# A change to a kernel

A Trainium2 kernel in raw Bass for eight cores. Each change is traced through the code before it is run; then its result is given, and at the end why.

## The inputs

From the reference program:

~~~python
D_MODEL = 1024
BATCH = 8
SEQ = 2048
DEPTH = 1
N_MEM = 256
CONV_DIM = 512
CONV_WIDTH = 31
N_HEADS = 8
N_KV_HEADS = 2
HEAD_DIM = 64
WINDOW = 128
BLOCK = 128
N_MEM_HEADS = 4
MEM_HEAD_DIM = 128
N_BUCKETS = 32
MAX_DISTANCE = 128
N_BRANCHES = 3
D_FF = int(math.ceil(8 * D_MODEL / 3 / 256)) * 256
DEEPNORM_ALPHA = (2 * DEPTH) ** 0.25
DEEPNORM_BETA = (8 * DEPTH) ** -0.25
LN_EPS = 1e-5
NEG_INF = -1e30
ATTN_Q_DIM = N_HEADS * HEAD_DIM
KV_DIM = N_KV_HEADS * HEAD_DIM
MEM_DIM = N_MEM_HEADS * MEM_HEAD_DIM
IN_WIDTHS = (2 * CONV_DIM, ATTN_Q_DIM, KV_DIM, KV_DIM, MEM_DIM, N_BRANCHES * D_MODEL)
IN_DIM = sum(IN_WIDTHS)
kernel_name = "hybrid_conv_window_gqa_memory_encoder"
def setup_inputs(seed: int = 0) -> dict:
    key = jax.random.key(seed)
    ks = jax.random.split(key, 24)
    f32 = jnp.float32
    L = DEPTH
    def nrm(k, shape, scale):
        return jax.random.normal(k, shape, f32) * scale
    beta = DEEPNORM_BETA
    return {
        "x": nrm(ks[0], (BATCH, SEQ, D_MODEL), 1.0),
        "mem": nrm(ks[1], (BATCH, N_MEM, D_MODEL), 1.0),
        "rel_bias": nrm(ks[2], (N_BUCKETS, N_HEADS), 0.5),
        "w_in": nrm(ks[3], (L, D_MODEL, IN_DIM), D_MODEL ** -0.5),
        "b_gate": nrm(ks[4], (L, N_BRANCHES * D_MODEL), 0.1),
        "conv_dw_w": nrm(ks[5], (L, CONV_WIDTH, CONV_DIM), CONV_WIDTH ** -0.5),
        "conv_dw_b": nrm(ks[6], (L, CONV_DIM), 0.02),
        "conv_ln_g": 1.0 + nrm(ks[7], (L, CONV_DIM), 0.02),
        "conv_ln_b": nrm(ks[8], (L, CONV_DIM), 0.02),
        "w_conv_out": nrm(ks[9], (L, CONV_DIM, D_MODEL), beta * CONV_DIM ** -0.5),
        "attn_sink": nrm(ks[10], (L, N_HEADS), 0.5),
        "w_attn_out": nrm(ks[11], (L, ATTN_Q_DIM, D_MODEL), beta * ATTN_Q_DIM ** -0.5),
        "w_mem_kv": nrm(ks[12], (L, D_MODEL, 2 * MEM_DIM), D_MODEL ** -0.5),
        "w_mem_out": nrm(ks[13], (L, MEM_DIM, D_MODEL), beta * MEM_DIM ** -0.5),
        "w_o": nrm(ks[14], (L, D_MODEL, D_MODEL), beta * D_MODEL ** -0.5),
        "ln1_g": 1.0 + nrm(ks[15], (L, D_MODEL), 0.02),
        "ln1_b": nrm(ks[16], (L, D_MODEL), 0.02),
        "w_ffn_in": nrm(ks[17], (L, D_MODEL, 2 * D_FF), D_MODEL ** -0.5),
        "w_ffn_out": nrm(ks[18], (L, D_FF, D_MODEL), beta * D_FF ** -0.5),
        "ln2_g": 1.0 + nrm(ks[19], (L, D_MODEL), 0.02),
        "ln2_b": nrm(ks[20], (L, D_MODEL), 0.02),
    }
~~~

## The kernel

This version passes the check below. Parts that the changes do not touch are left out, as marked.

~~~python
import math
import numpy as np
import concourse.bass as bass
import concourse.mybir as mybir
from concourse.bass_utils import run_bass_kernel_spmd
F32 = mybir.dt.float32
BF16 = mybir.dt.bfloat16
ALU = mybir.AluOpType
AF = mybir.ActivationFunctionType
D = 1024
T = 2048
NMEM = 256
IN_DIM = 5376
DFF = 2816
ALPHA = 2.0 ** 0.25
LN_EPS = 1e-5
KB = 1024
def _flat(deps):
    out = []
    for d in deps:
        if d is None:
            continue
        if isinstance(d, list):
            out.extend(_flat(d))
        elif isinstance(d, tuple) and len(d) > 0 and (d[0] == "E" or not isinstance(d[0], (tuple, list))):
            out.append(d)
        else:
            out.extend(_flat(d))
    return out
class Eng:
    def __init__(self, nc, eng, name, plan):
        self.nc, self.eng, self.name = nc, eng, name
        self.sem = nc.alloc_semaphore("sem_" + name)
        self.v = 0
        self.real = 0
        self.vmap = {}
        self.seen = {}
        self.plan = plan
        self.needed = set()
    def wait(self, deps):
        for tok in _flat(deps):
            if tok[0] == "E":
                _, src, v = tok
                k = id(src)
                if self.seen.get(k, 0) >= v:
                    continue
                self.seen[k] = v
                src.needed.add(v)
                if self.plan is not None:
                    self.eng.wait_ge(src.sem, src.vmap[v])
            else:
                sem, val = tok
                k = id(sem)
                if self.seen.get(k, 0) >= val:
                    continue
                self.eng.wait_ge(sem, val)
                self.seen[k] = val
    def run(self, fn, deps=(), inc=True):
        self.wait(deps)
        ins = fn()
        if inc:
            self.v += 1
            if self.plan is None or self.v in self.plan[self.name]:
                ins.then_inc(self.sem, 1)
                self.real += 1
                self.vmap[self.v] = self.real
            return ("E", self, self.v)
        return None
    def tok(self):
        return ("E", self, self.v)
class Slot:
    def __init__(self, nc, name):
        self.sem = nc.alloc_semaphore("dq_" + name)
        self.count = 0
    def tok(self):
        return (self.sem, self.count)
ORDER = (
    "wawawaawwawaaaawaawawwtamwawamtwwcmwaawuamcwtwcwawcmawcmmamcwawawcautwccamcuaacutwtwawmacmamwuwac"
    "cwcacwamccawwatwctwwacaagwaucwwacccaogmaggggcmoagacawgmccamtamgagcwoumcucwwcatwumcgacaawgcwmcaucc"
    "awkwacatmacaaakwwaawacctcwkwcacmctwacckaawaamwamcwkaummuaccmacktuawaamwacckcaaaawkaacatwbmauwmaam"
    "taauauaaaaaaaa"
)
def build_nc():
    plan = _build(None)[1]
    return _build(plan)[0]
def _build(plan):
    nc = bass.Bass("TRN2", target_bir_lowering=False)
    def din(name, shape):
        return nc.dram_tensor(name, list(shape), F32, kind="ExternalInput").ap()
    x_d = din("x", [T, D])
    xt_d = din("xt", [128, 4, 8, 512])
    memt_d = din("memt", [128, 8, NMEM])
    rbp_d = din("rbp", [32, 8])
    sinkp_d = din("sinkp", [1, 8])
    onehot_d = din("onehot", [32, 512])
    relvalid_d = din("relvalid", [1, 512])
    bgate_d = din("bgate", [128, 24])
    dwsc_d = din("dwsc", [128, 128])
    cvec_d = din("cvec", [128, 12])
    w_glu_d = din("w_glu", [128, 4, 2, 8, 128])
    w_q_d = din("w_q", [128, 8, 512])
# ... lines 102 to 104 left out
    w_g_d = din("w_g", [128, 4, 3, 8, 256])
    w_out_d = din("w_out", [128, 4, 3, 4, 256])
    w_o_d = din("w_o", [128, 8, D])
    w_f1_d = din("w_f1", [22, 128, 4, 4, 128])
# ... lines 109 to 111 left out
    out_d = nc.dram_tensor("out", [T, D], F32, kind="ExternalOutput").ap()
    gexp_d = nc.dram_tensor("gexp_scratch", [8, 512], BF16, kind="Internal")
    u_d = nc.dram_tensor("u_scratch", [128, 4, T + 48], BF16, kind="Internal")
    w1b_d = nc.dram_tensor("w1_bf16_cache", [22, 128, 4, 4, 128], BF16, kind="Internal").ap()
    y_d = nc.dram_tensor("y_scratch", [T, D], F32, kind="Internal").ap()
    pe = Eng(nc, nc.tensor, "pe", plan)
    act = Eng(nc, nc.scalar, "act", plan)
    dve = Eng(nc, nc.vector, "dve", plan)
    pool = Eng(nc, nc.gpsimd, "pool", plan)
    sp = Eng(nc, nc.sync, "sp", plan)
    engines = [pe, act, dve, pool, sp]
    _slot_n = [0]
    def new_slot(name="s"):
        _slot_n[0] += 1
        return Slot(nc, f"{name}{_slot_n[0]}")
    def dma(e, out, in_, slot, deps=()):
        e.wait(deps)
        e.eng.dma_start(out=out, in_=in_).then_inc(slot.sem, 16)
        slot.count += 16
        return slot.tok()
    ARENA = nc.alloc_sbuf_tensor("arena", [128, int(203.75 * KB) // 2], BF16)
    def V(kb, shape, dt=BF16, p0=0):
# ... lines 134 to 141 left out
        if len(shape) >= 3:
            names = "abcdefg"[:len(shape) - 1]
            pat = "p (" + " ".join(names) + ") -> p " + " ".join(names)
            a = a.rearrange(pat, **{nm: shape[i + 1] for i, nm in enumerate(names[:-1])})
        return a
    ident_bf = nc.alloc_sbuf_tensor("ident_bf", [128, 128], BF16)
    ident_f = nc.alloc_sbuf_tensor("ident_f", [128, 128], F32)
    ones_bf = nc.alloc_sbuf_tensor("ones_bf", [128, 128], BF16)
    bgate = nc.alloc_sbuf_tensor("bgate_sb", [128, 24], F32)
    dwsc = nc.alloc_sbuf_tensor("dwsc_sb", [128, 128], F32)
    ident4 = nc.alloc_sbuf_tensor("ident4", [128, 32], F32)
    cvec = nc.alloc_sbuf_tensor("cvec_sb", [128, 12], F32)
    esink8 = nc.alloc_sbuf_tensor("esink8", [128, 8], F32)
    rb33 = nc.alloc_sbuf_tensor("rb33", [32, 8], F32)
    stt = nc.alloc_sbuf_tensor("stt", [128, 4, 4], F32)
    mvt = nc.alloc_sbuf_tensor("mvt", [128, 4, 4], F32)
    hsum = nc.alloc_sbuf_tensor("hsum", [128, 2, 16], F32)
    eps_t = nc.alloc_sbuf_tensor("eps_t", [128, 3], F32)
    rs16 = nc.alloc_sbuf_tensor("rs16", [128, 32], F32)
    dnt = nc.alloc_sbuf_tensor("dnt", [128, 2, 8], F32)
    rdt = nc.alloc_sbuf_tensor("rdt", [128, 2, 8], F32)
    cst_s = nc.alloc_sbuf_tensor("cst_s", [128, 4, 8], F32)
    ps = nc.alloc_psum_tensor("ps", [128, 8, 512], F32)
    psb = ps[:].bitcast(BF16)
    class Banks:
        def __init__(self):
            self.free = [[] for _ in range(8)]
            self.busy = [False] * 8
            self.split = True
            self.pairs = [0, 2]
            self.singles = [4, 5, 6, 7]
            self.ptr = 0
        def _take(self, b, n):
            deps = []
            for i in range(n):
                assert not self.busy[b + i]
                self.busy[b + i] = True
                deps += self.free[b + i]
                self.free[b + i] = []
            return b, deps
        def alloc(self, n=1):
            if self.split:
                return self._take((self.pairs if n == 2 else self.singles).pop(0), n)
            if n == 2 and self.ptr % 2:
                self.ptr = (self.ptr + 1) % 8
            b = self.ptr
            self.ptr = (self.ptr + n) % 8
            return self._take(b, n)
        def release(self, b, tok, n=1):
            for i in range(n):
                self.free[b + i].append(tok)
                self.busy[b + i] = False
            if self.split:
                (self.pairs if n == 2 else self.singles).append(b)
        def merge(self):
            assert not any(self.busy)
            self.split = False
    banks = Banks()
    def bank2(b):
        return ps[:, b:b + 2, :].rearrange("p a b -> p (a b)")
    def mm(out, lhsT, rhs, start, stop, deps=(), inc=False, onto=False):
        return pe.run(lambda: nc.tensor.matmul(out, lhsT, rhs, start=start, stop=stop, skip_group_check=onto), deps, inc)
    xT = V(0, [128, 4, 8, 512])
# ... lines 205 to 208 left out
    UW = T + 48
# ... lines 210 to 228 left out
    sp3 = nc.alloc_sbuf_tensor("sp3", [128, 4, 6], BF16)
    row6 = nc.alloc_sbuf_tensor("row6", [6, 512], BF16)
    msk = nc.alloc_sbuf_tensor("msk", [6, 2, 128], BF16)
# ... lines 232 to 246 left out
    t_small = dma(sp, esink8[:], sinkp_d.partition_broadcast(128).rearrange("p a b -> p (a b)"), s_small)
    def load(out, in_, deps=(), e=None, name="ld"):
        return dma(e or pool, out, in_, new_slot(name), deps)
    t_glu, t_xt = {}, [[None] * 2 for _ in range(4)]
    def load_glu(c, half=None):
        for i in ((1, 0) if half is None else (half,)):
            t_glu[c, i] = load(wglu[:, c, i], w_glu_d[:, c, i])
    def load_xt(k):
        for h in range(2):
            t_xt[k][h] = load(xT[:, k, 4 * h:4 * h + 4, :], xt_d[:, k, 4 * h:4 * h + 4, :])
# ... lines 257 to 269 left out
    t_eps = pool.run(lambda: nc.gpsimd.memset(eps_t[:, 1:2], 4.0 * LN_EPS))
# ... lines 271 to 292 left out
    def later(n, fn):
        due.append([n, fn])
    def tick():
        ready = []
        for d in due:
            d[0] -= 1
            if d[0] <= 0:
                ready.append(d)
        for d in ready:
            due.remove(d)
        for d in ready:
            d[1]()
    def evac(dst, src, deps):
        ev["i"] += 1
        if ev["i"] % 3:
            return act.run(lambda: nc.scalar.copy(dst, src), deps)
        return dve.run(lambda: nc.vector.tensor_copy(dst, src), deps)
    def group8(lhs, rhs, k, deps, out=None):
        b, dd = banks.alloc(1)
        for kc in range(8):
            tk = mm(ps[:, b, :], lhs(kc), rhs(kc), kc == 0, kc == 7,
                    [dd, deps, t_xt[k][0]] if kc == 0 else [t_xt[k][kc // 4]], inc=(kc == 7))
        return b, tk
# ... lines 316 to 319 left out
    def g_gate(k, c):
        b, tk = group8(lambda kc: wglu[:, c, 1, kc, :], lambda kc: xT[:, k, kc, :], k, [t_glu[c, 1]])
        r = gst["i"] % 3
        gst["i"] += 1
        assert th_free[r] is not None
        t = act.run(lambda: nc.scalar.activation(th2[r], ps[:, b, :], AF.Tanh, scale=0.5), [tk, th_free[r]])
        th_free[r] = None
        banks.release(b, t)
        gpend[k, c] = (r, t)
    def g_a(k, c):
        b, tk = group8(lambda kc: wglu[:, c, 0, kc, :], lambda kc: xT[:, k, kc, :], k, [t_glu[c, 0]])
        r, t = gpend.pop((k, c))
        t_u[k, c] = dve.run(lambda: nc.vector.scalar_tensor_tensor(
            out=U0[:, c, 32 + k * 512:32 + (k + 1) * 512], in0=th2[r], scalar=1.0, in1=ps[:, b, :],
            op0=ALU.add, op1=ALU.mult), [tk, t])
        banks.release(b, t_u[k, c])
        th_free[r] = [t_u[k, c]]
        u_store(k, c)
        uq_pump()
    def p_q(k, h):
        b, tk = group8(lambda kc: wq[:, kc, h * 128:(h + 1) * 128], lambda kc: xT[:, k, kc, :], k, [t_wq])
        t_q[k, h] = evac(qT[:, h, k * 512:(k + 1) * 512], ps[:, b, :], [tk])
        banks.release(b, t_q[k, h])
    def p_k(k):
        b, tk = group8(lambda kc: wkv[:, kc, 0:128], lambda kc: xT[:, k, kc, :], k, [t_wkv])
        t_k[k] = evac(kT[:, k * 512:(k + 1) * 512], ps[:, b, :], [tk])
        banks.release(b, t_k[k])
    def p_v(k):
        b, dd = banks.alloc(1)
        for i4 in range(4):
            for kc in range(8):
                tk = mm(ps[:, b, i4 * 128:(i4 + 1) * 128], xT[:, k, kc, i4 * 128:(i4 + 1) * 128],
                        wkv[:, kc, 128:256], kc == 0, kc == 7,
                        [dd, t_wkv, t_xt[k]] if (i4 == 0 and kc == 0) else (), inc=(i4 == 3 and kc == 7))
        t_v[k] = evac(vaug[:, 4 * k:4 * k + 4, :, 0:64], ps[:, b, :].rearrange("p (t g c) -> p t g c", t=4, g=2), [tk])
        banks.release(b, t_v[k])
    def p_qm(k, h):
        b, tk = group8(lambda kc: wqm[:, kc, h * 128:(h + 1) * 128], lambda kc: xT[:, k, kc, :], k, [t_wqm])
        t_qm[k, h] = evac(qmT[:, h, k * 512:(k + 1) * 512], ps[:, b, :], [tk])
        banks.release(b, t_qm[k, h])
    t_mk, t_mv = {}, {}
    wm_done = [None]
    def p_mk(h):
        b, dd = banks.alloc(1)
        for kc in range(8):
            tk = mm(ps[:, b, 0:256], wmk[:, 0, kc, h * 128:(h + 1) * 128], memT[:, kc, :],
                    kc == 0, kc == 7, [dd, t_wmk[0], t_memt] if kc == 0 else (), inc=(kc == 7))
        t_mk[h] = evac(kmT[:, h, :], ps[:, b, 0:256], [tk])
        banks.release(b, t_mk[h])
    def p_mv(mc):
        b, dd = banks.alloc(1)
        for kc in range(8):
            tk = mm(ps[:, b, :], memT[:, kc, mc * 128:(mc + 1) * 128], wmk[:, 1, kc, :],
                    kc == 0, kc == 7, [dd, t_wmk[1], t_memt] if kc == 0 else (), inc=(kc == 7))
        t_mv[mc] = evac(vm129[:, mc, :, 0:128], ps[:, b, :].rearrange("p (a b) -> p a b", a=4), [tk])
        banks.release(b, t_mv[mc])
        wm_done[0] = tk
    btab = {}
    I32 = mybir.dt.int32
    def rsqrt(v, y, tmp, dep):
        t = dve.run(lambda: nc.vector.tensor_scalar(
            out=y.bitcast(I32), in0=v.bitcast(I32), scalar1=-0.5, scalar2=1597463007.0,
            op0=ALU.mult, op1=ALU.add), [dep])
        for _ in range(3):
            t = dve.run(lambda: nc.vector.tensor_tensor(out=tmp, in0=y, in1=y, op=ALU.mult), [t])
            t = dve.run(lambda: nc.vector.scalar_tensor_tensor(
                out=tmp, in0=tmp, scalar=-0.5, in1=v, op0=ALU.mult, op1=ALU.mult), [t])
            t = dve.run(lambda: nc.vector.scalar_tensor_tensor(
                out=y, in0=tmp, scalar=1.5, in1=y, op0=ALU.add, op1=ALU.mult), [t])
        return t
    def setup_bias():
        b, dd = banks.alloc(1)
        t_g = mm(ps[0:8, b, :], rb33[:], oh, True, True, [t_rb, dd], inc=True)
        t_b0 = act.run(lambda: nc.scalar.activation(ge, ps[0:8, b, :], AF.Exp), [t_g])
        banks.release(b, t_b0)
        t_b1 = dve.run(lambda: nc.vector.tensor_tensor(out=geb, in0=ge, in1=rv, op=ALU.mult), [t_b0, t_small])
        btab["st"] = load(gexp_d.ap(), geb, [t_b1], sp)
        btab["rev"] = load(Brev, bass.AP(gexp_d, 0, [[1, 128], [512, 8], [1, 384]]), [btab["st"]])
    def setup_cw():
        id4b = bass.AP(ident4, 0, [[ident4[:].ap[0][0], 128], [0, 32], [1, 32]])
        for c in range(4):
            dwb = bass.AP(dwsc, dwsc[:, c * 32:c * 32 + 1].offset, [[dwsc[:].ap[0][0], 128], [1, 32], [0, 32]])
            btab["cw"] = dve.run(lambda: nc.vector.tensor_tensor(out=cw[:, c, :, :], in0=id4b, in1=dwb, op=ALU.mult),
                                 [t_small, t_id4])
    def setup_rev():
        for kb in range(3):
            src = bass.AP(Brev.tensor, Brev[:, 0, kb * 128 + 127:kb * 128 + 128].offset,
                          [[Brev.ap[0][0], 128], [384, 8], [-1, 128]])
            btab["t"] = dve.run(lambda: nc.vector.tensor_copy(expB[:, kb, :, :], src), [btab["rev"]])
# ... lines 409 to 415 left out
    def u_store(k, c):
        lo = 512 * k + (32 if k else 0)
        hi = 512 * k + (544 if k < 3 else UW - 512 * 3)
        ud_tok[k, c] = dma(sp, u_d.ap()[:, c, lo:hi], U0[:, c, lo:hi], ud_slot[4 * k + c], [t_u[k, c], t_pads])
    def uq_load(i):
        if i < 16:
            uq_pend.append(i)
            uq_pump()
    def uq_pump():
        while uq_pend:
            k, c = cunits[uq_pend[0]]
            if (min(k + 1, 3), c) not in t_u:
                return
            uq_issue(uq_pend.pop(0))
    def uq_issue(i):
        k, c = cunits[i]
        r3 = i % 3
        deps = [uq_free[r3], btab["st"], btab["cw"]] + [ud_tok[kk, c] for kk in range(max(k - 1, 0), min(k + 2, 4))]
        for r in range(4):
            lo = 32 + 512 * k - 15 + r
            src = bass.AP(u_d, c * UW + lo, [[4 * UW, 32], [32 * 4 * UW, 4], [1, 540]])
            uq_tok[i] = dma(sp, UQr[r3][32 * r:32 * r + 32, :, 0:540], src, uq_slot[r3], deps)
    cst = {"cv": [[], [], [], []], "h": [[], [], [], []], "q": [[], [], [], []], "tr": [], "row": [], "bfree": [], "sp": []}
    t_sT = {}
    def conv_steps(k):
        steps = []
        S = {}
# ... lines 443 to 458 left out
            def hcopy():
                S["h", c] = dve.run(lambda: nc.vector.tensor_copy(cvh[c], cvs[c]), [S["cv", c], cst["h"][c]])
# ... lines 461 to 494 left out
        def tr():
            b, dd = banks.alloc(1)
            for blk in range(4):
                t_t = pe.run(lambda: nc.tensor.transpose(psb[0:6, b, blk * 128:(blk + 1) * 128], sp3[:, blk, :], ident_bf[:]),
                             [S["sp"], dd, t_ident] if blk == 0 else (), inc=(blk == 3))
            cst["tr"] = [t_t]
            S["row"] = dve.run(lambda: nc.vector.tensor_copy(row6[:], psb[0:6, b, 0:512]), [t_t, cst["row"]])
            banks.release(b, S["row"])
        def bcast():
            b, dd = banks.alloc(2)
            for i in range(2):
                t_m = mm(ps[:, b + i, :], msk[:, i, :], row6[:], True, True, [S["row"], dd, t_msk], inc=(i == 1))
            cst["row"] = [t_m]
            S["bc"] = act.run(lambda: nc.scalar.copy(mrb.rearrange("p s t -> p (s t)"), bank2(b)), [t_m, cst["bfree"]])
            banks.release(b, S["bc"], 2)
        def z0(i):
            S["z0", i] = dve.run(lambda: nc.vector.tensor_tensor(out=cvs[i], in0=cvs[i], in1=meanb, op=ALU.subtract),
                                 [S["bc"], S["h", i]])
# ... lines 513 to 524 left out
                def fin_s():
                    t_sT[k, c] = dve.run(lambda: nc.vector.scalar_tensor_tensor(
                        out=U0[:, c, 512 * k:512 * k + 512], in0=th2[r], scalar=1.0, in1=cvs[c],
                        op0=ALU.add, op1=ALU.mult), [t_z2])
                    th_free[r] = [t_sT[k, c]]
                    cst["cv"][c] = [t_sT[k, c]]
# ... lines 531 to 550 left out
    def w_S(n, kb):
# ... lines 552 to 564 left out
        banks.release(b, t_p, 2)
        def mult():
            t_b = dve.run(lambda: nc.vector.tensor_tensor(
                out=flat, in0=flat, in1=expB[:, kb, :, :].rearrange("p a b -> p (a b)"), op=ALU.mult), [t_p])
            wst.setdefault(("S", n), []).append((kblk, rp, t_b))
# ... lines 570 to 612 left out
        def s0():
            w_S(n, 0)
        def s1():
            w_S(n, 1)
        def v():
            if 1 <= n <= 16:
                w_V(n - 1)
        def s2():
            w_S(n, 2)
# ... lines 622 to 630 left out
    def m_S(u):
        tt, h = munits[u]
        r = u % 2
        b, dd = banks.alloc(2)
        for mc in range(2):
            tk = mm(ps[:, b + mc, :], kmT[:, h, mc * 128:(mc + 1) * 128], qmT[:, h, tt * 512:(tt + 1) * 512],
                    True, True, [dd, t_mk[h], t_qm[tt, h]] if mc == 0 else (), inc=(mc == 1))
        mst["S", u] = act.run(lambda: nc.scalar.activation(
            PTm[r].rearrange("p a b -> p (a b)"), bank2(b), AF.Exp, scale=scale_m), [tk, PTm_free[r]])
        banks.release(b, mst["S", u], 2)
    def m_V(u):
# ... lines 642 to 644 left out
        assert om_free[r] is not None
        b, dd = banks.alloc(2)
        for tbl in range(4):
            for mc in range(2):
                tk = mm(ps[:, b + tbl // 2, (tbl % 2) * 256:(tbl % 2) * 256 + 129],
                        PTm[r][:, mc, tbl * 128:(tbl + 1) * 128], vm129[:, mc, h, :], mc == 0, mc == 1,
                        [t_e, dd, t_mv[0], t_mv[1], t_vm1] if (tbl == 0 and mc == 0) else (), inc=(tbl == 3 and mc == 1))
        PTm_free[r] = [tk]
        dn = mdn[:, r, :]
# ... lines 654 to 660 left out
        t_o = dve.run(lambda: nc.vector.tensor_tensor(
            out=omtm[r].rearrange("p (a b) c -> p a b c", a=2), in0=num, in1=rd_b, op=ALU.mult), [t_rc, om_free[r]])
        banks.release(b, t_o, 2)
        mst["V", u] = t_o
        om_free[r] = None
    def m_T(u):
        tt, h = munits[u]
        r = u % 2
        t_o = mst.pop(("V", u))
        b, dd = banks.alloc(1)
        for tbl in range(4):
            t_tr = pe.run(lambda: nc.tensor.transpose(
                psb[:, b, tbl * 128:(tbl + 1) * 128], omtm[r][:, tbl, :], ident_bf[:]),
                [t_o, dd, t_ident] if tbl == 0 else (), inc=(tbl == 3))
        om_free[r] = [t_tr]
        t_omT[u] = evac(qmT[:, h, tt * 512:(tt + 1) * 512], psb[:, b, 0:512], [t_tr])
        banks.release(b, t_omT[u])
    mdn = nc.alloc_sbuf_tensor("mdn", [128, 2, 4], F32)
    def m_steps(u):
        def s():
            if u < 16:
                m_S(u)
        def v():
            if 1 <= u <= 16:
                m_V(u - 1)
        return ([(1.0, s)] if u < 16 else []) + ([(1.0, v)] if u else [])
    merged = [V(54, [128, 2, T]), V(116.5, [128, 2, T]), V(124.5, [128, 2, T]), V(132.5, [128, 2, T])]
    wgs = [V(32, [128, 3, 8, 256]), V(175.75, [128, 3, 8, 256])]
    wos = [V(48, [128, 3, 4, 256]), V(187.75, [128, 3, 4, 256])]
    gb = [V(44 + 2 * i, [128, 512], F32) for i in range(2)] + [V(62 + 2 * i, [128, 512], F32) for i in range(3)]
    gb_free = [[] for _ in range(5)]
    t_wg, t_wo_ = {}, {}
    c_state = {"i": 0}
    t_mg = {}
    w1c = {"j": 0}
    w1_raw = {}
    def load_wg(dp, deps):
        r = dp % 2
        for b in range(3):
            t_wg[dp, b] = load(wgs[r][:, b], w_g_d[:, dp, b], deps)
    def load_wos(dp, deps):
        t_wo_[dp] = load(wos[dp % 2], w_out_d[:, dp], deps)
    def cache_w1(n):
        j0 = w1c["j"]
        w1c["j"] = min(22, j0 + n)
        t = load(w1b_d[j0:w1c["j"]], w_f1_d[j0:w1c["j"]], [pe.tok()])
        for j in range(j0, w1c["j"]):
            w1_raw[j] = t
    def fold(buf, dep):
        G = buf.rearrange("p s k c -> p s (k c)")
        t1 = dve.run(lambda: nc.vector.tensor_tensor(out=G[:, 4:6, :], in0=G[:, 1:3, :], in1=G[:, 0:2, :], op=ALU.subtract), [dep])
        t2 = dve.run(lambda: nc.vector.tensor_tensor(out=G[:, 6, :], in0=G[:, 2, :], in1=G[:, 4, :], op=ALU.subtract), [t1])
        return dve.run(lambda: nc.vector.tensor_tensor(out=G[:, 1, :], in0=G[:, 3, :], in1=G[:, 6, :], op=ALU.subtract), [t2])
    def c_gate(dp, tt, dci, b):
        dc = 2 * dp + dci
        wg = wgs[dp % 2]
        bk, tk = group8(lambda kc: wg[:, b, kc, dci * 128:(dci + 1) * 128], lambda kc: xT[:, tt, kc, :], tt, [t_wg[dp, b]])
        r = c_state["i"] % 5
        c_state["i"] += 1
        t = act.run(lambda: nc.scalar.activation(
            gb[r], ps[:, bk, :], AF.Tanh, bias=bgate[:, b * 8 + dc:b * 8 + dc + 1], scale=0.5), [tk, gb_free[r], t_bg])
        banks.release(bk, t)
        c_state[b] = (r, t)
    def c_out(dp, tt, dci, b):
        wo = wos[dp % 2]
        if b == 0:
            src = lambda kc: U0[:, kc, 512 * tt:512 * tt + 512]
# ... lines 728 to 731 left out
        else:
            src = lambda kc: qmT[:, kc, 512 * tt:512 * tt + 512]
            dep = [t_omT[u] for u in range(4 * tt, 4 * tt + 4)]
        bk, dd = banks.alloc(1)
        for kc in range(4):
            tk = mm(ps[:, bk, :], wo[:, b, kc, dci * 128:(dci + 1) * 128], src(kc), kc == 0, kc == 3,
                    [dd, t_wo_[dp], dep] if kc == 0 else (), inc=(kc == 3))
        r, t = c_state[b]
        t_y = dve.run(lambda: nc.vector.scalar_tensor_tensor(
            out=gb[r], in0=gb[r], scalar=1.0, in1=ps[:, bk, :], op0=ALU.add, op1=ALU.mult), [tk, t])
        banks.release(bk, t_y)
        c_state["y", b] = t_y
        c_state["last"] = tk
        if b == 1:
            r0 = c_state[0][0]
            c_state["s"] = pool.run(lambda: nc.gpsimd.tensor_tensor(out=gb[r0], in0=gb[r0], in1=gb[r], op=ALU.add),
                                    [c_state["y", 0], t_y])
            gb_free[r] = [c_state["s"]]
        elif b == 2:
            r0 = c_state[0][0]
            t_mg[dp, tt, dci] = pool.run(lambda: nc.gpsimd.tensor_tensor(
                out=merged[dp][:, dci, tt * 512:(tt + 1) * 512], in0=gb[r0], in1=gb[r], op=ALU.add), [c_state["s"], t_y])
            gb_free[r0] = [t_mg[dp, tt, dci]]
            gb_free[r] = [t_mg[dp, tt, dci]]
    def c_main(dp, tt):
        out = []
        for dci in range(2):
            for b in range(3):
                out.append((1.7, lambda dci=dci, b=b: c_gate(dp, tt, dci, b)))
                out.append((0.85, lambda dci=dci, b=b: c_out(dp, tt, dci, b)))
        return out
    def in_order(order, **queues):
        queues = {k: [it for it in q if it[1] is not None] for k, q in queues.items()}
        at = dict.fromkeys(queues, 0)
        for ch in order:
            queues[ch][at[ch]][1]()
            at[ch] += 1
            tick()
        assert all(at[k] == len(queues[k]) for k in queues)
    def straight(items):
        for _, f in items:
            f()
            tick()
    def g_list(k, cs=range(4)):
        return [it for c in cs for it in ((1.7, lambda c=c: g_gate(k, c)), (1.7, lambda c=c: g_a(k, c)))]
    def q_list(k):
        return [(1.7, lambda h=h: p_q(k, h)) for h in range(4)]
    def kv_list(k):
        return [(1.7, lambda: p_k(k)), (1.7, lambda: p_v(k))]
    def qm_list(k):
        return [(1.7, lambda h=h: p_qm(k, h)) for h in range(4)]
    def run(fn):
        return (0.0, fn)
    def cat(ls):
        return [x for l in ls for x in l]
    W = [w_steps(n) for n in range(17)]
    M = [m_steps(u) for u in range(17)]
    CV = [conv_steps(k) for k in range(4)]
    straight(g_list(0, [0]))
    setup_bias()
    t_wq = load(wq, w_q_d)
    t_wkv = load(wkv, w_kv_d)
    t_wqm = load(wqm, w_qm_d)
    t_memt = load(memT, memt_d)
    t_wmk = [load(wmk[:, i], w_mkv_d[:, i]) for i in range(2)]
    load_xt(2)
    load_xt(3)
    straight(g_list(0, [1]) + [run(setup_cw)] + g_list(1, [0, 1]) +
          g_list(0, [2]) + g_list(1, [2]) + g_list(0, [3]) + g_list(1, [3]))
    for i in range(3):
        uq_load(i)
    straight(q_list(0) + [run(setup_rev)] + kv_list(0) + q_list(1) + kv_list(1))
    mkv = [(0.9, lambda h=h: p_mk(h)) for h in range(4)] + [(1.7, lambda mc=mc: p_mv(mc)) for mc in range(2)]
    wg_slot = [new_slot("wga") for _ in range(3)]
    wos_slot = new_slot("wosa")
    def wg_drip(b, i):
        def go():
            assert (3, 3) in t_u
            t_wg[0, b] = dma(pool, wgs[0][:, b, 2 * i:2 * i + 2], w_g_d[:, 0, b, 2 * i:2 * i + 2], wg_slot[b], [pe.tok()])
        return (1.0, go, lambda: (3, 3) in t_u)
    def wos_drip(b):
        def go():
            assert (3, 3) in t_q
            t_wo_[0] = dma(pool, wos[0][:, b], w_out_d[:, 0, b], wos_slot, [pe.tok()])
        return (2.0, go, lambda: (3, 3) in t_q)
    def load_b():
        load_wg(1, [[t_sT[3, c] for c in range(4)]])
        load_wos(1, [])
        cache_w1(3)
    mains = (qm_list(0) + qm_list(1) + mkv + q_list(2) + kv_list(2) + g_list(2) + g_list(3) + q_list(3) + kv_list(3) +
             qm_list(2) + qm_list(3) + c_main(0, 0) + c_main(0, 1) + c_main(0, 2) + c_main(0, 3))
    in_order(ORDER, a=mains, w=cat(W), m=cat(M), t=[(0.3, lambda n=n: w_T(n)) for n in range(16)],
             u=[(0.3, lambda u=u: m_T(u)) for u in range(16)], c=cat(CV), g=[wg_drip(b, i) for b in range(3) for i in range(4)],
             o=[wos_drip(b) for b in range(3)], b=[(1.0, load_b)], k=[(1.0, lambda: cache_w1(1))] * 8)
    while due:
        tick()
    banks.merge()
    w_o_sb = V(140.5, [128, 8, D])
    ln1t = V(193.75, [128, 2, D], F32)
    ln2t = [V(0, [128, D], F32), V(12, [128, D], F32)]
    X1 = [V(o, [128, D], F32) for o in (156.5, 160.5, 164.5, 172.5)] + [V(68 + 4 * i, [128, D], F32) for i in range(12)]
    HB = [V(o, [128, D], F32) for o in (112, 58, 62)]
    x1T = V(0, [128, 2, 2, 8, 512])
    SA = V(156.5, [128, 3, 4, 512])
    x1b = [V(62 + 2 * i, [128, D]) for i in range(3)]
    w2 = [V(68 + 2 * j, [128, D]) for j in range(22)]
    actT = [V(116.5 + 2 * j, [128, 1024]) for j in range(20)] + [V(54, [128, 1024]), V(56, [128, 1024])]
    w1s = [V(o, [128, 7, 4, 128]) for o in (32, 39, 46, 186.5)]
    TU = [V(168.5 + 2 * i, [128, 512], F32) for i in range(3)]
    TG = [V(174.5 + 2 * i, [128, 512], F32) for i in range(6)]
    junk = V(201.75, [128, D])
    a_done = pe.tok()
    for i in range(2):
        gb[i] = V(168.5 + 2 * i, [128, 512], F32)
        gb_free[i] = [gb_free[i], a_done]
    cache_w1(4)
    t_ln1 = load(ln1t, bass.AP(ln1_d.tensor, 0, [[0, 128], [D, 2], [1, D]]), [a_done, t_sT[3, 3]], sp)
    load_wg(2, [pe.tok()])
    load_wos(2, [])
    cache_w1(4)
    straight(cat([c_main(1, tt) for tt in range(4)]))
    load_wg(3, [pe.tok()])
    load_wos(3, [])
    t_wo = load(w_o_sb, w_o_d, [a_done])
    cache_w1(3)
    straight(cat([c_main(2, tt) for tt in range(4)]))
    dp2_done = pe.tok()
    w1_tok = {}
    s_w2 = new_slot("w2")
    e_state = {}
    a_tok = {}
    w2_tok = {}
    def load_w2(j):
        w2_tok[j] = load(w2[j], w_f2_d[:, j, :], x1_free[4 + j // 2])
    w1_free = [[dp2_done], [dp2_done, gb_free[0]], [dp2_done, gb_free[1]], []]
    w1_slot = [new_slot("w1") for _ in range(4)]
    def load_w1(u):
        if u < 44 and u not in w1_tok:
            w1_tok[u] = dma(sp, w1s[u % 4][:, 0:4], w1b_d[u % 22], w1_slot[u % 4], [w1_free[u % 4], w1_raw[u % 22]])
    def fold_w1(u):
        if u < 44 and u not in w1_folded:
            w1_folded.add(u)
            w1_tok[u] = fold(w1s[u % 4], w1_tok[u])
    w1_folded = set()
    t_x, x1_st, x1_free = {}, {}, {}
    x_slot = [new_slot("x") for _ in range(16)]
    st_slot = [new_slot("st") for _ in range(16)]
    def load_x(tb, deps):
        t_x[tb] = dma(sp, X1[tb], x_d[tb * 128:(tb + 1) * 128, :], x_slot[tb], deps)
    for u in range(3):
        load_w1(u)
    for tb in range(3):
        load_x(tb, [dp2_done])
    straight(c_main(3, 0))
    for u in range(3):
        straight(c_main(3, u + 1))
        fold_w1(u)
    c_done = pe.tok()
    g_done = t_mg[3, 3, 1]
    w1_free[3] = [c_done, g_done]
    for tb in (3, *range(4, 16)):
        load_x(tb, [c_done, g_done])
    load_w1(3)
    t_silu = act.run(lambda: nc.scalar.activation(dnt[:, 0, 0:1], eps_t[:, 0:1], AF.Silu), [c_done, t_eps])
    x1b_free = [[g_done], [g_done], [g_done]]
    def ln_stats(buf, deps, k):
        st = stt[:, k % 4, :]
        return act.run(lambda: nc.scalar.activation(junk, buf, AF.Square, accum_out=st[:, 1:2]), deps)
    def ln_tiny(t_st, k, sum_ap, ei):
        st = stt[:, k % 4, :]
        mv = mvt[:, k % 4, :]
        t1 = dve.run(lambda: nc.vector.tensor_scalar(
            out=mv[:, 0:1], in0=sum_ap, scalar1=1.0 / D, scalar2=None, op0=ALU.mult), [t_st])
        t2 = dve.run(lambda: nc.vector.scalar_tensor_tensor(
            out=mv[:, 1:2], in0=mv[:, 0:1], scalar=mv[:, 0:1], in1=eps_t[:, ei:ei + 1],
            op0=ALU.mult, op1=ALU.subtract), [t1, t_eps])
        return dve.run(lambda: nc.vector.scalar_tensor_tensor(
            out=mv[:, 1:2], in0=st[:, 1:2], scalar=1.0 / D, in1=mv[:, 1:2], op0=ALU.mult, op1=ALU.subtract), [t2])
    def ln_rstd(t3, k, out):
        return pool.run(lambda: nc.gpsimd.tensor_tensor(
            out=out, in0=mvt[:, k % 4, 1:2], in1=eps_t[:, 2:3], op=ALU.pow), [t3, t_eps])
    def ln_center(buf, tab, k, deps):
        return dve.run(lambda: nc.vector.scalar_tensor_tensor(
            out=buf, in0=buf, scalar=mvt[:, k % 4, 0:1], in1=tab, op0=ALU.subtract, op1=ALU.mult), deps)
    def ln_scale(buf, dst, rs, tab, deps):
        return dve.run(lambda: nc.vector.scalar_tensor_tensor(
            out=dst, in0=buf, scalar=rs, in1=tab, op0=ALU.mult, op1=ALU.add), deps)
    def ln_scale_ap(buf, rs, tab, deps):
        t = act.run(lambda: nc.scalar.activation(buf, buf, AF.Identity, scale=rs), deps)
        return pool.run(lambda: nc.gpsimd.tensor_tensor(out=buf, in0=buf, in1=tab, op=ALU.add), [t])
    d_state = {}
    t_x1T = [None] * 16
    def d_mm(tb, mid=lambda: None):
        bO, dO = banks.alloc(2)
        for half in range(2):
            for kc in range(8):
                tk = mm(ps[:, bO + half, :], merged[kc // 2][:, kc % 2, tb * 128:(tb + 1) * 128],
                        w_o_sb[:, kc, half * 512:(half + 1) * 512], kc == 0, kc == 7,
                        [dO, t_wo] + [t_mg[dp, tb // 4, i] for dp in range(4) for i in range(2)]
                        if (half == 0 and kc == 0) else (), inc=(half == 1 and kc == 7))
            if half == 0:
                mid()
        d_state["mm", tb] = (bO, tk)
    def d_H(tb):
        bO, tk = d_state.pop(("mm", tb))
        xb = X1[tb]
        t_h = dve.run(lambda: nc.vector.scalar_tensor_tensor(
            out=xb, in0=xb, scalar=2.0 * ALPHA, in1=bank2(bO), op0=ALU.mult, op1=ALU.add,
            accum_out=hsum[:, 0, tb:tb + 1]), [tk, t_x[tb]])
        banks.release(bO, t_h, 2)
        d_state["h", tb] = t_h
    def d_S(tb):
        d_state["st", tb] = ln_stats(X1[tb], [d_state.pop(("h", tb)), c_done, d_state.get(("st", tb - 1))], tb)
    def d_small(tb):
        mv = mvt[:, tb % 4, :]
        sm = hsum[:, 0, tb:tb + 1]
        d_state["mean", tb] = act.run(lambda: nc.scalar.activation(mv[:, 0:1], sm, AF.Identity, scale=1.0 / D))
        t1 = act.run(lambda: nc.scalar.activation(mv[:, 1:2], sm, AF.Square, scale=1.0 / D))
        t2 = act.run(lambda: nc.scalar.activation(
            mv[:, 3:4], stt[:, tb % 4, 1:2], AF.Identity, bias=eps_t[:, 1:2], scale=1.0 / D), [d_state["st", tb]])
        t3 = pool.run(lambda: nc.gpsimd.tensor_tensor(out=mv[:, 1:2], in0=mv[:, 3:4], in1=mv[:, 1:2], op=ALU.subtract), [t1, t2])
        d_state["rs", tb] = ln_rstd(t3, tb, rs16[:, tb:tb + 1])
    y_pend = []
    def d_Y(tb):
        d_state["y", tb] = ln_center(X1[tb], ln1t[:, 0, :], tb, [d_state["mean", tb], d_state["st", tb], t_ln1])
        def store():
            x1_st[tb] = dma(sp, y_d[tb * 128:(tb + 1) * 128, :], X1[tb], st_slot[tb], [d_state["y", tb]])
        y_pend.append(store)
    def d_C(tb):
        r = tb % 3
        t_ln = ln_scale(X1[tb], x1b[r], rs16[:, tb:tb + 1], ln1t[:, 1, :], [d_state["rs", tb], d_state["y", tb], x1b_free[r]])
        d_state["cb", tb] = t_ln
        x1_free[tb] = [x1_st[tb], t_ln]
    def d_Tpe(tb):
        r = tb % 3
        t_cb = d_state.pop(("cb", tb))
        bT, dT = banks.alloc(1)
        for kc in range(8):
            t_tr = pe.run(lambda: nc.tensor.transpose(
                psb[:, bT, kc * 128:(kc + 1) * 128], x1b[r][:, kc * 128:(kc + 1) * 128], ident_bf[:]),
                [t_cb, dT] if kc == 0 else (), inc=(kc == 7))
        x1b_free[r] = [t_tr]
        d_state["tr", tb] = (bT, t_tr)
    def d_Tev(tb):
        bT, t_tr = d_state.pop(("tr", tb))
        t_x1T[tb] = act.run(lambda: nc.scalar.copy(
            x1T[:, tb // 8, (tb // 4) % 2, :, (tb % 4) * 128:(tb % 4 + 1) * 128], psb[:, bT, :].rearrange("p (a b) -> p a b", a=8)), [t_tr])
        banks.release(bT, t_x1T[tb])
    s_out = [new_slot("out") for _ in range(3)]
# ... lines 981 to 983 left out
    def e_start():
        e_state["dep"] = pe.tok()
        hb_free[1] = [e_state["dep"]]
    sa_tok = {}
    def e_sums(P, deps):
        A11, A12 = x1T[:, P, 0, 0:4, :], x1T[:, P, 0, 4:8, :]
        A21, A22 = x1T[:, P, 1, 0:4, :], x1T[:, P, 1, 4:8, :]
        def sub(out, a, b, d=(), op=ALU.subtract):
            f = "p k t -> p (k t)"
            return dve.run(lambda: nc.vector.tensor_tensor(
                out=out.rearrange(f), in0=a.rearrange(f), in1=b.rearrange(f), op=op), d)
        t1 = sub(SA[:, 0], A21, A22, [t_x1T[8 * P:8 * P + 8], deps], ALU.add)
        t2 = sub(SA[:, 1], SA[:, 0], A11, [t1])
        t3 = sub(A21, A11, A21)
        t4 = sub(SA[:, 2], A12, SA[:, 1], [t2])
        sa_tok[P] = [None, t1, t2, t3, t4]
# ... lines 1000 to 1002 left out
    def f1_operands(u):
        P, v = u // 22, u % 22
        return (P, v // 2, v % 2, w1s[u % 4], x1T[:, P, 0, 0:4, :], x1T[:, P, 0, 4:8, :],
                x1T[:, P, 1, 0:4, :], x1T[:, P, 1, 4:8, :])
    def prod(b, W, form, rhs, first, deps):
        for kc in range(4):
            tk = mm(ps[:, b, :], W[:, form, kc, :], rhs[:, kc, :], first and kc == 0, kc == 3,
                    deps if kc == 0 else (), inc=(kc == 3), onto=not first)
        return tk
    def grab(buf, b, deps):
        return act.run(lambda: nc.scalar.copy(buf, ps[:, b, :]), deps)
    def plus(buf, b, deps):
        return dve.run(lambda: nc.vector.tensor_tensor(out=buf, in0=buf, in1=ps[:, b, :], op=ALU.add), deps)
    def silu(buf, src, deps):
        return act.run(lambda: nc.scalar.activation(buf, src, AF.Silu), deps)
    def times(dst, up, gate, deps, eng=None):
        if eng is None:
            return pool.run(lambda: nc.gpsimd.tensor_tensor(out=dst, in0=up, in1=gate, op=ALU.mult), deps)
        return dve.run(lambda: nc.vector.tensor_tensor(out=dst, in0=up, in1=gate, op=ALU.mult), deps)
    def f1_period(cur, prev, fill=lambda: None, part=None):
# ... lines 1023 to 1042 left out
        if new:
# ... lines 1044 to 1047 left out
            if up:
                gg = unit[cur - 1]
                a_tok[2 * i, 0] = times(actT[2 * i][:, 0:512], s["T"][0], gg["T"][0], [s["c11"], gg["g11"], e_state["dep"]])
                free["11"] = a_tok[2 * i, 0]
                t_free["g", n]["11"] = a_tok[2 * i, 0]
        if silu12:
            silu12.pop()()
        if prev is not None:
            z, dz = banks.alloc(1)
            t = prod(z, Wq, 4, SA[:, 0], True, [dz, sa[1]])
            q["c22"] = plus(q["T"][2], z, [t, q["t3"]])
            fill()
        if part == "head":
            return
        if cur is not None and "tu" not in unit[cur]:
            s = unit[cur]
            t = prod(s["x"], W, 6, SA[:, 1], False, [s["t1"], sa_tok[P][2]])
            s["tu"] = grab(s["T"][1], s["x"], [t, free.get("12"), tg0])
            if not up:
                s["g11"] = silu(s["T"][0], s["T"][0], [s["c11"]])
        if prev is not None:
            t = prod(q["x"], Wq, 1, A22q, False, [q["t3"]])
            if not upq:
                q["g22"] = silu(q["T"][2], q["T"][2], [q["c22"]])
                q["g21"] = silu(q["T"][3], ps[:, q["x"], :], [t, d_free[0]])
                banks.release(q["x"], q["g21"])
            else:
                a_tok[2 * iq, 1] = d_free[0] = times(j1[:, 512:1024], ps[:, q["x"], :], g["T"][3], [t, g["g21"], e_state["dep"]], dve)
                banks.release(q["x"], d_free[0])
            fill()
            t = prod(z, Wq, 2, SA[:, 2], False, [q["c22"], sa[4]])
            w1_free[prev % 4] = [t]
            e_state["mm"] = t
            q["c12"] = plus(q["T"][1], z, [t, q["tu"]])
            banks.release(z, q["c12"])
            if not upq:
                def later12():
                    q["g12"] = silu(q["T"][1], q["T"][1], [q["c12"]])
                silu12.append(later12)
            else:
                a_tok[2 * iq + 1, 1] = times(j2[:, 512:1024], q["T"][2], g["T"][2], [q["c22"], g["g22"], e_state["dep"]])
                c_free[0] = c_free[1] = a_tok[2 * iq + 1, 1]
                a_tok[2 * iq + 1, 0] = times(j2[:, 0:512], q["T"][1], g["T"][1], [q["c12"], g["g12"]])
                t_free["u",]["12"] = t_free["g", iq % 2]["12"] = a_tok[2 * iq + 1, 0]
        if cur is not None and part is None:
            fold_w1(cur + 2)
    c_free = [None, None]
    d_free = [None]
    def load_hb(tb):
        if tb < 16:
            r = tb % 3
            hb_tok[tb] = dma(sp, HB[r], y_d[tb * 128:(tb + 1) * 128, :], hb_slot[r], [x1_st[tb], hb_free[r]])
    f2_jobs = {}
    def f2_mms(tb):
        c0 = (tb % 8) * 128
        hh = (tb % 8) // 4
        bO, dO = banks.alloc(2)
        if tb % 8:
            order = [(half, j) for half in range(2) for j in range(22)]
        else:
            order = [(half, j) for js in (range(20), range(20, 22)) for half in range(2) for j in js]
        def job(half, j):
            return mm(ps[:, bO + half, :], actT[j][:, c0:c0 + 128], w2[j][:, half * 512:(half + 1) * 512], j == 0, j == 21,
                      [dO if j == 0 else None, w2_tok[j], a_tok[j, hh]], inc=((half, j) == (1, 21)))
        return bO, [lambda half=half, j=j: job(half, j) for half, j in order]
    def f2_mm(tb, hooks):
        bO, jobs = f2_jobs.pop(tb, None) or f2_mms(tb)
        for i, f in enumerate(jobs):
            if len(jobs) - i in hooks:
                hooks[len(jobs) - i]()
            tk = f()
        return bO, tk
    def f2_block(tb, hooks={}):
        r = tb % 3
        bO, tk = f2_mm(tb, hooks)
        xb = HB[r]
        t_h = dve.run(lambda: nc.vector.scalar_tensor_tensor(
            out=xb, in0=xb, scalar=ALPHA, in1=bank2(bO), op0=ALU.mult, op1=ALU.add,
            accum_out=hsum[:, 1, tb:tb + 1]), [tk, hb_x[tb]])
        banks.release(bO, t_h, 2)
        t_st2 = ln_stats(xb, [t_h], tb)
        t3 = ln_tiny(t_st2, tb, hsum[:, 1, tb:tb + 1], 0)
        t_rs2 = ln_rstd(t3, tb, rs16[:, 16 + tb:17 + tb])
        t_y = ln_center(xb, ln2t[0], tb, [t3, e_state["ln2"]])
        t_ln = ln_scale(xb, xb, rs16[:, 16 + tb:17 + tb], ln2t[1], [t_rs2, t_y])
        hb_free[r] = [dma(sp, out_d[tb * 128:(tb + 1) * 128, :], xb, s_out[r], [t_ln])]
        load_hb(tb + 3)
    hb_x = {}
    def hb_prep(tb):
        if tb < 16:
            hb_x[tb] = ln_scale_ap(HB[tb % 3], rs16[:, tb:tb + 1], ln1t[:, 1, :], [hb_tok[tb], d_state["rs", tb]])
    def d_chain(t, lo, hi):
        while y_pend:
            y_pend.pop(0)()
        if lo <= t - 4 < hi:
            d_Tpe(t - 4)
        if lo <= t < hi:
            d_S(t)
            d_small(t)
        if lo <= t - 4 < hi:
            d_Tev(t - 4)
        if lo <= t - 2 < hi:
            d_C(t - 2)
        if lo <= t - 1 < hi:
            d_Y(t - 1)
    def f1_begin(u, second=False):
        f1_period(u, None, part="second" if second else "head")
    for tb in range(16):
# ... lines 1156 to 1178 left out
    def f1_drain(u, tb):
        f2_jobs[tb] = f2_mms(tb)
        def fill():
            for _ in range(5):
                f2_jobs[tb][1].pop(0)()
        f1_period(None, u, fill)
    f1_drain(21, 0)
    assert not w2_order
    load_w1(24)
    load_w1(25)
    f1_done = [e_state["mm"]]
    for i in range(2):
        e_state["ln2"] = load(ln2t[i], bass.AP(ln2_d.tensor, D * i, [[0, 128], [1, D]]), f1_done, sp)
    hb_free[0] = [x1_free[15]]
    hb_free[2] = x1b_free
    for P in range(2):
        if P == 0:
            e_sums(1, [e_state["mm"]])
            for tb in range(3):
                load_hb(tb)
            hb_prep(0)
        for tb in range(8 * P, 8 * P + 8):
            if tb not in (7, 15):
                hb_prep(tb + 1)
            f2_block(tb, {24: lambda: f1_begin(22), 8: lambda: f1_begin(22, True)} if tb == 7 else {})
            if tb in (1, 2):
                fold_w1(23 + tb)
        if P == 0:
            for u in range(22, 44):
                f1_period(u, u - 1 if u > 22 else None)
                if u == 32:
                    hb_prep(8)
            f1_drain(43, 8)
    sp.wait([s.tok() for s in s_out])
    return nc, {e.name: set(e.needed) for e in engines}
def _t5_bucket_np(rel):
    half, max_exact = 16, 8
    base = np.where(rel > 0, half, 0)
    n = np.abs(rel)
    nf = np.maximum(n, 1).astype(np.float32)
    large = max_exact + (np.log(nf / np.float32(max_exact)) / np.float32(math.log(128 / max_exact))
                         * np.float32(half - max_exact)).astype(np.int32)
    large = np.minimum(large, half - 1)
    return base + np.where(n < max_exact, n, large)
def _consts():
    j = np.arange(512)
    rel = j - 255
    valid = (np.abs(rel) <= 128) & (j < 511)
    bucket = _t5_bucket_np(rel.astype(np.int32))
    onehot = np.zeros((32, 512), np.float32)
    onehot[bucket[valid], j[valid]] = 1.0
    relvalid = valid.astype(np.float32)[None, :]
    return onehot, relvalid
# ... lines 1232 to 1269 left out
def kernel(**inputs):
    in_maps = prepare_inputs(inputs)
    nc = build_nc()
    res = run_bass_kernel_spmd(nc, in_maps, core_ids=list(range(8)))
    return np.stack([np.asarray(r["out"], np.float32) for r in res.results], 0)
~~~

## The check

Each version is built for the chip and then run in the instruction-level simulator with its race detector on. The run must end, and the outputs must be finite and agree with the reference within bounds. A version can fail by a data race, a semaphore race, a deadlock, NaN or inf, wrong values, a read of memory that it has not written, or a refusal by the build. The simulator fills memory that was never written with NaN and refuses most reads of bytes that still belong to an earlier tile.

## Change 1, to the kernel above

~~~diff
--- before.py
+++ after.py
@@ -76,8 +76,8 @@
         return (self.sem, self.count)
 ORDER = (
     "wawawaawwawaaaawaawawwtamwawamtwwcmwaawuamcwtwcwawcmawcmmamcwawawcautwccamcuaacutwtwawmacmamwuwac"
-    "cwcacwamccawwatwctwwacaagwaucwwacccaogmaggggcmoagacawgmccamtamgagcwoumcucwwcatwumcgacaawgcwmcaucc"
-    "awkwacatmacaaakwwaawacctcwkwcacmctwacckaawaamwamcwkaummuaccmacktuawaamwacckcaaaawkaacatwbmauwmaam"
+    "cwcacwamccawwatwctwwacaagwaucwwacccaogmaggggcmoagacawgmccamtamgagcwoumcucwwatwumcgaaacwgccwmcaucc"
+    "awkwacatmacaaakwwaawacctcwkwcacmtwakacawacamcwamcwkaummuaccmacktuawaamwacckcaaaawkaacatwbmauwmaam"
     "taauauaaaaaaaa"
 )
 def build_nc():
@@ -698,8 +698,8 @@
         r = dp % 2
         for b in range(3):
             t_wg[dp, b] = load(wgs[r][:, b], w_g_d[:, dp, b], deps)
-    def load_wos(dp, deps):
-        t_wo_[dp] = load(wos[dp % 2], w_out_d[:, dp], deps)
+            if b == 0:
+                t_wo_[dp] = load(wos[r], w_out_d[:, dp])
     def cache_w1(n):
         j0 = w1c["j"]
         w1c["j"] = min(22, j0 + n)
@@ -816,7 +816,6 @@
         return (2.0, go, lambda: (3, 3) in t_q)
     def load_b():
         load_wg(1, [[t_sT[3, c] for c in range(4)]])
-        load_wos(1, [])
         cache_w1(3)
     mains = (qm_list(0) + qm_list(1) + mkv + q_list(2) + kv_list(2) + g_list(2) + g_list(3) + q_list(3) + kv_list(3) +
              qm_list(2) + qm_list(3) + c_main(0, 0) + c_main(0, 1) + c_main(0, 2) + c_main(0, 3))
@@ -847,11 +846,9 @@
     cache_w1(4)
     t_ln1 = load(ln1t, bass.AP(ln1_d.tensor, 0, [[0, 128], [D, 2], [1, D]]), [a_done, t_sT[3, 3]], sp)
     load_wg(2, [pe.tok()])
-    load_wos(2, [])
     cache_w1(4)
     straight(cat([c_main(1, tt) for tt in range(4)]))
     load_wg(3, [pe.tok()])
-    load_wos(3, [])
     t_wo = load(w_o_sb, w_o_d, [a_done])
     cache_w1(3)
     straight(cat([c_main(2, tt) for tt in range(4)]))
@@ -1117,6 +1114,40 @@
                 hooks[len(jobs) - i]()
             tk = f()
         return bO, tk
+    def f2_last(tb):
+        c0 = (tb % 8) * 128
+        r = tb % 3
+        xb = HB[r]
+        b, dO = banks.alloc(2)
+        st, mv = stt[:, tb % 4, :], mvt[:, tb % 4, :]
+        tok = []
+        for i, (lo, n) in enumerate(((0, 512), (512, 256), (768, 256))):
+            for j in range(22):
+                tk = mm(bank2(b)[:, lo:lo + n], actT[j][:, c0:c0 + 128], w2[j][:, lo:lo + n], j == 0, j == 21,
+                        [dO, a_tok[j, 1]] if i == 0 else (), inc=(j == 21))
+            tok.append(tk)
+        sm = [hsum[:, 1, tb:tb + 1], mv[:, 3:4]]
+        sq = [st[:, 1:2], st[:, 2:3]]
+        parts = [(0, 768), (768, 1024)]
+        t_sq = []
+        for i, (lo, hi) in enumerate(parts):
+            t_h = dve.run(lambda: nc.vector.scalar_tensor_tensor(
+                out=xb[:, lo:hi], in0=xb[:, lo:hi], scalar=ALPHA, in1=bank2(b)[:, lo:hi], op0=ALU.mult, op1=ALU.add,
+                accum_out=sm[i]), [tok[1 + i], hb_x[tb]])
+            t_sq.append(act.run(lambda: nc.scalar.activation(junk[:, lo:hi], xb[:, lo:hi], AF.Square, accum_out=sq[i]), [t_h]))
+        t1 = dve.run(lambda: nc.vector.tensor_scalar(
+            out=mv[:, 0:1], in0=sm[0], scalar1=sm[1], scalar2=1.0 / D, op0=ALU.add, op1=ALU.mult), [t_h])
+        t2 = dve.run(lambda: nc.vector.scalar_tensor_tensor(
+            out=mv[:, 1:2], in0=mv[:, 0:1], scalar=mv[:, 0:1], in1=eps_t[:, 0:1],
+            op0=ALU.mult, op1=ALU.subtract), [t1, t_eps])
+        t3 = dve.run(lambda: nc.vector.tensor_scalar(
+            out=st[:, 3:4], in0=sq[0], scalar1=sq[1], scalar2=1.0 / D, op0=ALU.add, op1=ALU.mult), t_sq)
+        t3 = dve.run(lambda: nc.vector.tensor_tensor(out=mv[:, 1:2], in0=st[:, 3:4], in1=mv[:, 1:2], op=ALU.subtract), [t2, t3])
+        t_rs = ln_rstd(t3, tb, rs16[:, 16 + tb:17 + tb])
+        t_y = [ln_center(xb[:, lo:lo + 512], ln2t[0][:, lo:lo + 512], tb, [t_sq, t1]) for lo in (0, 512)]
+        for i, lo in enumerate((0, 512)):
+            t_ln = ln_scale(xb[:, lo:lo + 512], xb[:, lo:lo + 512], rs16[:, 16 + tb:17 + tb], ln2t[1][:, lo:lo + 512], [t_rs, t_y[i]])
+            dma(sp, out_d[tb * 128:(tb + 1) * 128, lo:lo + 512], xb[:, lo:lo + 512], s_out[r], [t_ln])
     def f2_block(tb, hooks={}):
         r = tb % 3
         bO, tk = f2_mm(tb, hooks)
@@ -1200,6 +1231,9 @@
         for tb in range(8 * P, 8 * P + 8):
             if tb not in (7, 15):
                 hb_prep(tb + 1)
+            if tb == 15:
+                f2_last(tb)
+                break
             f2_block(tb, {24: lambda: f1_begin(22), 8: lambda: f1_begin(22, True)} if tb == 7 else {})
             if tb in (1, 2):
                 fold_w1(23 + tb)
~~~

### Trace

1. The hunks.
- ORDER: letters are moved in lines 2 and 3. This touches the issue order of the queues c, a, w, k, t, u, m, g and the bank lists `singles` and `pairs`.
- `load_wg`/`load_wos`: `load_wos` is removed. `t_wo_[dp] = load(wos[r], w_out_d[:, dp])` is now issued inside `load_wg` after the b == 0 gate load, on the Pool queue, with no deps.
- `load_b`, and after `load_wg(2, ...)` and `load_wg(3, ...)`: the three `load_wos` calls are dropped.
- New `f2_last(tb)`: PSUM pair `b, b+1`, three matmul groups, `HB[r]`, `hsum`, `mvt`, `stt`, `junk`, `rs16`, `ln2t`, `s_out[r]`.
- The final loop calls `f2_last(15)` in place of `f2_block(15)`.

2. Do the ORDER letter counts hold? Line 2 differs between "cucww" and "mcaucc". Old: "catwumcgacaawgcw", 16 letters: c4 a4 t1 w3 u1 m1 g2. New: "atwumcgaaacwgccw", 16 letters: a4 t1 w3 u1 m1 c4 g2. Line 3 differs between "cacm" and "wamcwkaumm". Old: "ctwacckaawaam", 13 letters: c3 t1 w2 a5 k1 m1. New: "twakacawacamc", 13 letters: t1 w2 a5 k1 c3 m1. The multisets match, so the final assert of `in_order` holds.

3. Does the reorder break a dependency? The c steps move later relative to the a, t, w, u, g, k and m steps. The c and w step bodies (conv_c, stats, split, fin, w_S, w_V, w_T) are left out, so their key lookups and bank use cannot be traced. The moved b letter is not among the changes. This place stays open, and the finding does not rest on it.

4. Does the `wos` load lose a wait? The old `load_wos(2, [])` ran on Pool after `load_wg(2, [pe.tok()])`, with no deps of its own. It relied on Pool's sequencer having already executed the wait on the PE token. In the new code, `load(wgs[r][:, 0], ..., deps)` calls `e.wait(deps)` first, and the `wos` DMA is issued next on the same queue, behind that wait.
- dp = 2: `pe.tok()` covers all of `c_main(0, *)`, the last readers of `wos[0]`. MATMULs complete in program order according to the Trainium skill, "PSUM — Partial Sum Buffer".
- dp = 3: the token covers `c_main(1, *)`, the readers of `wos[1]`.
- dp = 1: the wait on `t_sT[3, c]` precedes the load as before.
- `load` uses `new_slot`, so each DMA has its own semaphore, and `c_out` waits on `t_wo_[dp]`. The guard is kept.

5. The matmuls of `f2_last(15)`: c0 = 7·128 = 896, r = 0, xb = HB[0]. `bank2(b)` is 1024 fp32 columns wide, so columns 0:512 are bank b and columns 512:1024 are bank b+1.
- i = 0: columns 0:512, bank b, giving tok[0].
- i = 1: columns 512:768, bank b+1 lower half, giving tok[1].
- i = 2: columns 768:1024, bank b+1 upper half, giving tok[2].

Each output is at most 512 columns inside one bank. `w2_tok[j]` is not in the deps, but PE already waited on every `w2_tok[j]` in `f2_mms` for earlier blocks (`seen`). `a_tok[j, 1]` matches hh = 7 // 4 = 1, and it is waited on in group 0 for every j.

6. Do the accumulation flags interfere? Group 2's j == 0 start clears the written-bits of the whole bank b+1, not its data. Group 1 has finished its 22 matmuls by then in program order, and nothing accumulates onto 512:768 again. Its sums survive, so the values are right as far as the bits go.

7. The first evacuation. With i = 0, `parts[0] = (0, 768)`, and the DVE op reads `bank2(b)[:, 0:768]` with deps `[tok[1 + 0], hb_x[tb]]`. That read covers bank b and columns 0:256 of bank b+1, on all 128 partitions. It waits only for tok[1], the last matmul of group 1.

8. What orders this read against group 2? The 22 matmuls of i = 2 have deps `()` because of `if i == 0 else ()`. They are issued on PE before any DVE token of this function exists, so PE waits for nothing from DVE. DVE waits for tok[1] only, so no edge runs either way. Once tok[1] fires, PE streams 22 matmuls of N = 256 into columns 256:512 of bank b+1, roughly 2.4 µs when warm. In the same window DVE reads 768 fp32 columns at 1x, under 1 µs, the last third of them in bank b+1. `hb_x[15]` comes from `hb_prep(15)`, called at tb = 14, so it is long satisfied. DVE's queue holds only block 14's LN tail, which finishes during groups 0 and 1.

9. Is a disjoint column range enough? The Trainium skill, "PSUM — Partial Sum Buffer", states that a TensorE write and a VectorE read on the same bank and quadrant collide even at disjoint columns. The guard must be by bank × quadrant, not by address. Both accesses here span all four quadrants of bank b+1. This is an unordered PE-write/DVE-read pair in one bank, present by construction on every schedule. `f2_block` avoided it by waiting on the final `tk` of both banks.

10. The second evacuation, i = 1: columns 768:1024 wait on tok[2], after all PE writes. The `ACT` squares read SBUF `xb` after their `t_h` and touch no PSUM.

11. The small statistics. The slot is 15 % 4 = 3.
- `mv[:, 3:4]` is written by the second `accum_out`, and `st[:, 1:2]` and `st[:, 2:3]` by the two squares, each before their reads.
- t1 waits on the last `t_h`. That raises DVE's own semaphore past the first `t_h` as well, and the DVE queue is strict FIFO.
- t3 waits on both `t_sq` entries. `st[:, 3:4]` is written before it is read.
- Both pointer scalars are fp32 and start at partition 0.
- The two `junk` writes are disjoint, 0:768 and 768:1024. Their order against block 14's `junk` write rests on the ACT queue and the DVE chain in between. This is a possible report, not a certain one.

12. The tail. `ln_center` waits on `t_sq` and t1, so the in-place write follows the ACT reads. It omits `e_state["ln2"]`, which DVE already waited on in block 0. Both stores add 16 to `s_out[0]`, and the closing `sp.wait` uses the full count, so it passes only after both land. HB[0]'s earlier store, of block 12, was waited on by `load_hb(15)`. Not releasing the bank pair at the end harms nothing.

13. Weighing. The ORDER counts, the `wos` move and the tail close on printed lines, while the reorder's effect on the hidden c and w steps stays untraced. The certain fault is in steps 7 to 9: DVE reads bank b+1 after tok[1] while group 2 writes the same bank with no wait either way. The forecast is a PSUM bank conflict reported as a data race. A pass would require the detector to compare byte ranges only.

Verdict before the run: it fails with a data race (chance of passing: 27 in 100).

### Result

The version failed with a data race.

~~~text
PsumBankConflict: PSUM bank conflict (core 0): DVE READ(ps) and the earlier PE WRITE(ps) both use PSUM bank 7, partitions 0-31, and nothing orders them: the earlier instruction is PE instruction #5626 and engine DVE is only synchronized with PE instructions through #5605.
Prior Instruction I-10684 :  PE Matmult out=[dt.float32@ps_set+3840:[[4096, 128], [1, 256]]] in=[dt.bfloat16@arena_set+56064:[[104320, 128], [1, 256]], dt.bfloat16@arena_set+28544:[[104320, 128], [1, 128]]] start_tensor_calc=False stop_tensor_calc=False tile_size=(128, 128) tile_position=(0, 0) 
Current Instruction I-10687 : DVE TensorScalarPtr out=[dt.float32@arena_set+28672:[[52160, 128], [1, 768]], dt.float32@hsum_set+31:[[32, 128], [1, 1]]] in=[dt.float32@arena_set+28672:[[52160, 128], [1, 768]], 1.189207115002721, dt.float32@ps_set+3072:[[4096, 128], [1, 768]]] op0=AluOpType.mult reverse0=False op1=AluOpType.add reverse1=False apply_transpose=False is_tensor_scalar_addr=False is_scalar_tensor_tensor=True is_tensor_tensor_scan=False negate_second_output=False  update:S[sem_dve]++1
~~~

## Trying a fix

Steps 7 to 9 found this. `ps_set+3840` is bank 7, column 256: group 2, instruction #5626. The DVE read starts at 3072, bank 6, and spans 768 columns; `tok[1]` covers PE through #5605. Group 2 needs its own bank, which keeps the early 768-column evacuation.

~~~diff
--- before.py
+++ after.py
@@ -1120,10 +1120,12 @@
         xb = HB[r]
         b, dO = banks.alloc(2)
+        b2, d2 = banks.alloc(1)
         st, mv = stt[:, tb % 4, :], mvt[:, tb % 4, :]
+        srcs = [bank2(b)[:, 0:768], ps[:, b2, 0:256]]
         tok = []
         for i, (lo, n) in enumerate(((0, 512), (512, 256), (768, 256))):
             for j in range(22):
-                tk = mm(bank2(b)[:, lo:lo + n], actT[j][:, c0:c0 + 128], w2[j][:, lo:lo + n], j == 0, j == 21,
-                        [dO, a_tok[j, 1]] if i == 0 else (), inc=(j == 21))
+                tk = mm(bank2(b)[:, lo:lo + n] if i < 2 else srcs[1], actT[j][:, c0:c0 + 128], w2[j][:, lo:lo + n], j == 0, j == 21,
+                        [dO, a_tok[j, 1]] if i == 0 else (d2 if i == 2 else ()), inc=(j == 21))
             tok.append(tk)
         sm = [hsum[:, 1, tb:tb + 1], mv[:, 3:4]]
@@ -1133,5 +1135,5 @@
         for i, (lo, hi) in enumerate(parts):
             t_h = dve.run(lambda: nc.vector.scalar_tensor_tensor(
-                out=xb[:, lo:hi], in0=xb[:, lo:hi], scalar=ALPHA, in1=bank2(b)[:, lo:hi], op0=ALU.mult, op1=ALU.add,
+                out=xb[:, lo:hi], in0=xb[:, lo:hi], scalar=ALPHA, in1=srcs[i], op0=ALU.mult, op1=ALU.add,
                 accum_out=sm[i]), [tok[1 + i], hb_x[tb]])
             t_sq.append(act.run(lambda: nc.scalar.activation(junk[:, lo:hi], xb[:, lo:hi], AF.Square, accum_out=sq[i]), [t_h]))
~~~

DVE's first read now touches banks 6 and 7, both complete at `tok[1]`; group 2 writes another bank, read after `tok[2]`. After pair 6 and 7 the pointer wraps to bank 0, which block 12 released; `d2` carries that release. The risk left is a second fault in the new tail, such as the two squares' `junk` writes or the statistics, or wrong values from the reorder. The printed waits cover the tail, so a pass is likely. Chance of passing: 88 in 100.

The patched version passed the check.

The run confirms that with the third group in a bank of its own the bank conflict is gone and nothing else is reported; the patched version was not run on a chip. The patch cures the fault and keeps the early evacuation of 768 columns. It gives up only one more PSUM bank and adds the wait `d2`. The `ORDER` and `wos` hunks passed with the rest, but no run tested either alone.

## Why change 1 failed

The rule comes from the Trainium skill, "PSUM — Partial Sum Buffer": a TensorE write and a VectorE access must be ordered per bank × quadrant, even at disjoint columns. Before the change, `f2_block` read both banks only after `tk`, the last matmul into either. By that page, where the two accesses meet in time, a chip raises `PSUM_COLLISION` and a colliding read mostly returns wrong data (not run on a chip).

The trace in hindsight. Steps 7 to 9 decided it, and they hold.

Step 3 left the reorder open, since it turns on the c and w bodies; these are printed in part, not left out whole as the step says. The patched version differs from the failing one only inside `f2_last`, so in the simulator the reorder, the `wos` move of step 4 and the `junk` doubt of step 11 raise no report. The doubt in step 13 is settled: for this PE write and DVE read in PSUM the detector goes by bank and 32-partition quadrant, not by byte range. The timings in step 8 were estimates, not measured.

To carry over. When a PSUM output is split into column groups so that evacuation can start early, map each group and each read to its 512-column bank. A read and a matmul that share a bank and a 32-partition quadrant must be ordered, one waiting for the other, even where their columns are disjoint.
